# A change to a kernel

A Trainium2 kernel in Tile. Each change is traced through the code before it is run; then its result is given, and at the end why.

## The inputs

From the reference program:

~~~python
D_MODEL = 1024
BATCH = 1
SEQ = 512
DEPTH = 2
GRID_W = 64
CTX_LEN = 256
D_MIX = D_MODEL
F_GROUPS = 4
F_GROUP_DIM = 64
F_WIDTH = F_GROUPS * F_GROUP_DIM
MLA_HEADS = 8
QK_NOPE_DIM = 64
QK_ROPE_DIM = 32
V_HEAD_DIM = 64
MLA_WIDTH = MLA_HEADS * V_HEAD_DIM
Q_LORA_RANK = 256
KV_LORA_RANK = 128
CONV_WIDTH = D_MIX - F_WIDTH - MLA_WIDTH
CONV_KERNEL = 31
D_IN = F_WIDTH + Q_LORA_RANK + KV_LORA_RANK + QK_ROPE_DIM + 2 * CONV_WIDTH
SPLITS = (F_WIDTH,
          F_WIDTH + Q_LORA_RANK,
          F_WIDTH + Q_LORA_RANK + KV_LORA_RANK,
          F_WIDTH + Q_LORA_RANK + KV_LORA_RANK + QK_ROPE_DIM)
D_FF = 4 * D_MODEL
N_MOD = 6
ROPE_BASE = 10000.0
ROPE_AXIS_DIM = QK_ROPE_DIM // 2
ATTN_SCALE = (QK_NOPE_DIM + QK_ROPE_DIM) ** -0.5
Q_BLOCK = 128
EPS = 1e-6
kernel_name = "hybrid_fourier_mla_conformer_dit"
_drawn_inputs = setup_inputs
def setup_inputs(seed: int = 0) -> dict:
    key = jax.random.key(seed)
    ks = jax.random.split(key, 24)
    f32 = jnp.float32
    L = DEPTH
    def nrm(k, shape, scale):
        return jax.random.normal(k, shape, f32) * scale
    return {
        "x": nrm(ks[0], (BATCH, SEQ, D_MODEL), 1.0),
        "c": nrm(ks[1], (BATCH, D_MODEL), 1.0),
        "ctx": nrm(ks[2], (BATCH, CTX_LEN, D_MODEL), 1.0),
        "c_ctx": nrm(ks[3], (D_MODEL,), 1.0),
        "w_mod": nrm(ks[4], (L, D_MODEL, N_MOD * D_MODEL), 0.5 * D_MODEL ** -0.5),
        "b_mod": nrm(ks[5], (L, N_MOD * D_MODEL), 0.01),
        "norm1_g": 1.0 + nrm(ks[6], (L, D_MODEL), 0.05),
        "w_in": nrm(ks[7], (L, D_MODEL, D_IN), D_MODEL ** -0.5),
        "q_norm_g": 1.0 + nrm(ks[8], (L, Q_LORA_RANK), 0.05),
        "w_uq": nrm(ks[9], (L, Q_LORA_RANK, MLA_HEADS * (QK_NOPE_DIM + QK_ROPE_DIM)), Q_LORA_RANK ** -0.5),
        "kv_norm_g": 1.0 + nrm(ks[10], (L, KV_LORA_RANK), 0.05),
        "w_ukv": nrm(ks[11], (L, KV_LORA_RANK, MLA_HEADS * (QK_NOPE_DIM + V_HEAD_DIM)), KV_LORA_RANK ** -0.5),
        "w_fourier": nrm(ks[12], (L, F_WIDTH, F_WIDTH), F_WIDTH ** -0.5),
        "w_dw": nrm(ks[13], (L, CONV_KERNEL, CONV_WIDTH), CONV_KERNEL ** -0.5),
        "b_dw": nrm(ks[14], (L, CONV_WIDTH), 0.01),
        "conv_ln_g": 1.0 + nrm(ks[15], (L, CONV_WIDTH), 0.05),
        "conv_ln_b": nrm(ks[16], (L, CONV_WIDTH), 0.01),
        "w_pw2": nrm(ks[17], (L, CONV_WIDTH, CONV_WIDTH), CONV_WIDTH ** -0.5),
        "w_o": nrm(ks[18], (L, D_MIX, D_MODEL), D_MIX ** -0.5),
        "norm2_g": 1.0 + nrm(ks[19], (L, D_MODEL), 0.05),
        "w_mlp1": nrm(ks[20], (L, D_MODEL, D_FF), D_MODEL ** -0.5),
        "w_mlp2": nrm(ks[21], (L, D_FF, D_MODEL), D_FF ** -0.5),
        "final_norm_g": 1.0 + nrm(ks[22], (D_MODEL,), 0.05),
    }
def setup_inputs(seed=0):
    import zlib
    import numpy as np
    out = dict(_drawn_inputs(seed))
    spreads = {}
    factors = {'ctx': 5.358,
     'b_mod': 2.717,
     'norm1_g': 5.255,
     'q_norm_g': 8.0,
     'kv_norm_g': 8.0,
     'b_dw': 8.0,
     'conv_ln_g': 7.186,
     'conv_ln_b': 8.0}
    for name, (base, spread) in spreads.items():
        noise = np.random.default_rng([zlib.crc32(name.encode()), seed]).standard_normal(out[name].shape)
        drawn = base * np.exp(spread * noise) if base else spread * noise
        out[name] = __import__('jax').numpy.asarray(drawn.astype(out[name].dtype))
    for name, factor in factors.items():
        out[name] = (out[name] * factor).astype(out[name].dtype)
    return out
~~~

## The kernel

This version passes the check below. Parts that the changes do not touch are left out, as marked.

~~~python
import contextlib
import numpy as np
import concourse.bass as bass
import concourse.bacc as bacc
import concourse.tile as tile
from concourse import mybir
from concourse.bass_utils import run_bass_kernel_spmd
F32 = mybir.dt.float32
F32R = mybir.dt.float32r
BF16 = mybir.dt.bfloat16
AF = mybir.ActivationFunctionType
ALU = mybir.AluOpType
AX = mybir.AxisListType
PSUM = bass.MemoryType.PSUM
P = 128
D = 1024
KT = D // P
S = 512
C = 256
T = S + C
DEPTH = 2
H = 8
EPS = 1e-6
SCALE = 96.0 ** -0.5
DFF = 4096
TAPS = 31
PAD = TAPS // 2
HALF = S // 2 + 1
HCOL = HALF + 1
# ... lines 30 to 39 stand in the diff
               ("lng", 2), ("lnb", 2), ("wdw", 2 * TAPS)):
    for _l in range(DEPTH):
        _V[_n, _l] = (_nv, _w)
        _nv += _w
_V["gf", 0] = (_nv, 8)
_nv += 8
NV = _nv
POOL_TAPS = (12, 0)
EARLY_TAPS = (56, 60)
CONV_END = (6, 5)
ROWS = ("VVVVA", "VAVVA")
def body(tc, A, out):
    nc = tc.nc
    V, SC, PE, GP, SY = nc.vector, nc.scalar, nc.tensor, nc.gpsimd, nc.sync
    cnt = [0]
    def f(ap):
        return ap.bitcast(F32)
    def nm(s):
        cnt[0] += 1
        return f"{s}{cnt[0]}"
    def pool(name, **kw):
        cm = tc.tile_pool(name=nm(name), bufs=1, **kw)
        p = cm.__enter__()
        return p, lambda: cm.__exit__(None, None, None)
    cst, cst_close = pool("cst")
    wp, wp_close = pool("wp")
# ... lines 66 to 68 left out
    srow = dp.tile([1, 2, D], F32, name="srow")
    pvp = list(pool("pvp", space=PSUM))
    rot = [0]
    def ps():
        return psp.tile([P, 1024], F32, tag="ps", name=nm("ps"), bufs=2)
    def psb():
        return pvp[0].tile([P, 1024], F32, tag="pv", name=nm("pv"), bufs=1)
    def pst():
        return psp.tile([P, 512], F32, tag="tr", name=nm("tr"), bufs=2)
    def psr():
        rot[0] += 1
        return psb() if rot[0] % 3 == 0 else ps()
    def tmp(n=T):
        return tp.tile([P, T], F32, tag="t", name=nm("t"), bufs=4)[:, :n]
    def small(n):
        return tp.tile([P, 8], F32, tag="sm", name=nm("sm"), bufs=12)[:, :n]
# ... lines 85 to 90 left out
    mod = [[cst.tile([P, 48], F32, name=f"mod{l}{v}") for v in range(2)] for l in range(DEPTH)]
    av = [[cst.tile([P, 16], F32, name=f"av{l}{v}") for v in range(2)] for l in range(DEPTH)]
# ... lines 93 to 98 left out
    wcfg = {"raw": [(wp, 2)], "hl": [(wp, 2)], "i": 0}
    def load_w(src, n, dst=None, tag="hl", bufs=2):
        i = wcfg["i"]
        wcfg["i"] += 1
        rp, rb = wcfg["raw"][i % len(wcfg["raw"])]
        raw = rp.tile([P, 1024], F32, tag="raw", name=nm("raw"), bufs=rb)[:, :n]
        SY.dma_start(raw, src)
        if dst is None:
            dst, bufs = wcfg["hl"][i % len(wcfg["hl"])]
        w = dst.tile([P, 2, n], F32R, tag=tag, name=nm(tag), bufs=bufs)
        SC.activation(w[:, 0], raw, AF.Copy)
        GP.tensor_tensor(w[:, 1], raw, f(w[:, 0]), ALU.subtract)
        return w
    def mm(o, l, r, start, stop):
        PE.matmul(o, lhsT=l, rhs=r, start=start, stop=stop)
    def mm3(outs, whi, wlo, first, last):
        for o, ah, al in outs:
            mm(o, whi, ah, first, False)
            mm(o, whi, al, False, False)
        for o, ah, al in outs:
            mm(o, wlo, ah, False, last)
    def rstd_cols(sqs, nt, n):
        pt = pst()
        for t in range(nt):
            for i, sq in enumerate(sqs):
                mm(pt[:, 2 * t:2 * t + 2], sq[:, t * P:(t + 1) * P], ones, i == 0, i == len(sqs) - 1)
        var = small(nt)
        V.tensor_scalar(var, pt[:, 0:2 * nt:2], 1.0 / n, EPS, ALU.mult, ALU.add)
        rs = small(nt)
        GP.tensor_tensor(rs, var, mhalf[:, :nt], ALU.pow)
        return rs
    def bcast(rs, nt, pt):
        for t in range(nt):
            mm(pt[:, t * P:(t + 1) * P], rs[:, t:t + 1].to_broadcast([P, P]), ident, True, True)
        return pt
    def add_square(acc, src, first):
        if first:
            SC.activation(acc, src, AF.Square)
        else:
            s = tmp(acc.shape[-1])
            SC.activation(s, src, AF.Square)
            V.tensor_tensor(acc, acc, s, ALU.add)
    def set_a(l, w, v):
        V.scalar_tensor_tensor(av[l][v][:, 8 * w:8 * w + 8], mod[l][v][:, 24 * w + 8:24 * w + 16], 1.0,
                               vc("g1" if w == 0 else "g2", l), ALU.add, ALU.mult)
    segall = [(0, S, 0), (S, T, 1)]
    bg = []
    def tick():
        for g in list(bg):
            if next(g, 0) == 0:
                bg.remove(g)
    def norm_chain(xt, acc, seg, l, w, h):
        a, b, v = seg
        n = b - a
        rs = rstd_cols([q(a, b) for q in acc], n // P, D)
        yield 1
        bc = bcast(rs, n // P, pst())
        for k in range(KT):
            if k == KT // 2:
                yield 1
            t = tmp(n)
            V.scalar_tensor_tensor(t, xt(k, a, b), av[l][v][:, 8 * w + k:8 * w + k + 1], bc[:, :n],
                                   ALU.mult, ALU.mult)
            sh = mod[l][v][:, 24 * w + k:24 * w + k + 1]
            hi, lo = h(k, 0, a, b), h(k, 1, a, b)
# ... lines 164 to 203 stand in the diff
        rs = rstd_cols([q(a, b) for q in acc], n // P, D)
        yield 1
        bc = bcast(rs, n // P, pst())
        if a == 0:
            yield 1
        for k in range(KT):
            o = op.tile([P, n], F32, tag="o", name=nm("o"), bufs=8)
            V.scalar_tensor_tensor(o, xt(k, a, b), vc("gf", 0, k), bc[:, :n], ALU.mult, ALU.mult)
            SY.dma_start(out[:, k, a:b], o)
        yield 1
    def lin(ws, h, parts, hook=None):
        pts = [psr() for _ in ws]
        o0 = parts[0][0]
        for k in range(KT):
            for w, pt in zip(ws, pts):
                mm3([(pt[:, a - o0:b - o0], h(k, 0, a, b), h(k, 1, a, b)) for a, b, _ in parts],
                    w[:, 0, k * P:(k + 1) * P], w[:, 1, k * P:(k + 1) * P], k == 0, k == KT - 1)
            if hook is not None:
                hook(k)
        return pts
    def silu_(t, n):
        s = tmp(n)
        SC.activation(s, t, AF.Sigmoid)
        V.tensor_tensor(t, t, s, ALU.mult)
    def open_mods(nw):
# ... lines 229 to 238 stand in the diff
            V.tensor_tensor_reduce(j, w, c[:, v], 1.0, vc("bmod", l, g), ALU.mult, ALU.add, mod[l][v][:, g:g + 1])
    def start(h):
        cv = pool("cv", side="right")
        wk, wk_close = pool("wk", side="right")
        x0, x0_close = pool("x0", side="right")
        ws, ws_close = pool("ws", side="right")
        SY.dma_start(cpp, A["cpp"])
        silu_(cpp.rearrange("p a b -> p (a b)"), 2 * KT)
        xt = [x0.tile([P, T], F32, name=nm("x0")) for _ in range(KT)]
        acc = x0.tile([P, T], F32, name="sq0")
        bcs = x0.tile([P, T], F32, name="bcs")
        c = ws.tile([P, 2, D], F32, name="cb")
        for k in range(KT):
            SY.dma_start(xt[k][:, 0:S], A["x"][:, k, 0:S])
            add_square(acc[:, 0:S], xt[k][:, 0:S], k == 0)
            if k == 6:
                SY.dma_start(c, A["crow"].to_broadcast([P, 2, D]))
                for v in range(2):
                    for hf in range(2):
                        silu_(c[:, v, hf * 512:hf * 512 + 512], 512)
            if k == 3:
                SY.dma_start(vec, A["vec"])
                SY.dma_start(ident, A["ident"])
        SY.dma_start(srow, c[0:1])
        def row(a, b):
            n = b - a
            rs = rstd_cols([acc[:, a:b]], n // P, D)
            SC.activation(bcs[:, a:b], bcast(rs, n // P, pst())[:, :n], AF.Copy)
        def scale_x(k, v):
            a, b, _ = segall[v]
            if v or k in (0, 1, 2, 5):
                V.tensor_tensor(xt[k][:, a:b], xt[k][:, a:b], bcs[:, a:b], ALU.mult)
            else:
                with tc.issue_after(held[0]) if held[0] else contextlib.nullcontext():
                    GP.tensor_tensor(xt[k][:, a:b], xt[k][:, a:b], bcs[:, a:b], ALU.mult)
# ... lines 274 to 276 left out
        def put_h(k, v):
            a, b, _ = segall[v]
            m, hi, lo, hf = ms[k][v], h(k, 0, a, b), h(k, 1, a, b), xt[k][:, a:b]
            SC.activation(hf, hf, AF.Identity, bias=m[:, 0:1], scale=m[:, 2:3])
            SC.activation(hi, hf, AF.Copy)
            i = GP.tensor_tensor(lo, hf, f(hi), ALU.subtract).ins
            if v == 0:
                held[0] = i
        def put_mod(k, v, ww):
            m = ms[k][v]
            for i in range(2):
                j = ws.tile([P, D], BF16, tag="mj", name=nm("mj"), bufs=1)
                V.tensor_tensor_reduce(j, ww[i], c[:, v], 1.0, vc("bmod", 0, 8 * i + k), ALU.mult, ALU.add, m[:, i:i + 1])
            V.scalar_tensor_tensor(m[:, 2:3], m[:, 1:2], 1.0, vc("g1", 0, k), ALU.add, ALU.mult)
        pts = [ps(), ps(), psb(), pst()]
        dst = [pts[j // 2][:, j % 2 * 512:j % 2 * 512 + 512] for j in (0, 1, 2, 3, 6, 4, 5)]
        for k in range(KT):
            ms.append([x0.tile([P, 4], F32, name=nm("m0")) for _ in range(2)])
        def load_mod(k):
            ww[k] = []
            for i in range(2):
                ww[k].append(ws.tile([P, D], F32, tag="mw", name=nm("mw"), bufs=4))
# ... lines 299 to 338 left out
    def mixer(l, h, x_close, w0, ex_close, pag, cvp):
        last = l == DEPTH - 1
        nq = S if last else T
        seg = segall[:1] if last else segall
# ... lines 343 to 361 left out
        for ct in range(2):
            us.append([cv.tile([P, b - a + 2 * PAD], F32, name=nm("u")) for a, b, _ in seg])
# ... lines 364 to 366 left out
        def glu(ct, pa, pg, parts):
            o0 = parts[0][0]
# ... lines 369 to 376 left out
        def pair_ctx(js, pt):
            os = [pt[:, i * 512:i * 512 + C] for i in range(len(js))]
# ... lines 379 to 386 left out
        def kv_chain(sq, kg):
            rs = rstd_cols([sq], 6, P)
# ... lines 389 to 410 left out
        def q_chain(sqs):
            yield 1
            rs = rstd_cols(sqs, nq // P, 256)
# ... lines 414 to 422 left out
        def rope_key():
            raw = wp.tile([P, 1024], F32, tag="raw", name=nm("raw"), bufs=2)[:, :512]
            SY.dma_start(raw, A["wkr"][l])
            raw = raw.rearrange("p (k n) -> p k n", k=KT)
# ... lines 427 to 484 left out
        wcfg.update(raw=[(wp, 2)], hl=[(wp, 2)])
# ... lines 486 to 497 left out
        for t0 in range(0, ntok, 2):
            pt = psr()
            for t in range(t0, t0 + 2):
                o = pt[:, (t - t0) * 512:(t - t0) * 512 + 256]
                c0 = t * P
                for k in range(KT):
                    w = wz[k // 4]
                    r = slice((k % 4) * 256, (k % 4) * 256 + 256)
                    hi, lo = h(k, 0, c0, c0 + P), h(k, 1, c0, c0 + P)
# ... lines 507 to 510 left out
            src = pt.rearrange("p (t n) -> p t n", t=2)[:, :, 0:256]
# ... lines 512 to 518 left out
        def make_v():
            wv = kw.pop("v")
            for t in range(6):
# ... lines 522 to 527 left out
                if t % 2:
                    d, src = vt[:, t - 1:t + 1], pt.rearrange("p (t h n) -> p t h n", t=2, h=4)
                    SC.activation(d[:, :, :, 0], src, AF.Copy)
                    V.tensor_tensor(d[:, :, :, 1], src, f(d[:, :, :, 0]), ALU.subtract)
        def products(w, src, put):
            for cols in [[c] for c in w[2]] if pap else [w[2]]:
                o0 = cols[0][0]
                pt = pap[0].tile([P, 512], F32, tag="p1", name=nm("p1"), bufs=1) if pap else ps()
# ... lines 536 to 571 left out
        wf = wp.tile([P, 1024], F32, tag="raw", name=nm("wf"), bufs=2)[:, :512].rearrange("p (k n) -> p k n", k=2)
        SY.dma_start(wf, A["wf"][l])
        wab = []
        pt = psr()
# ... lines 576 to 578 left out
        for ab in range(2):
            w = unit().rearrange("p h n -> p (h n)")[:, :1024].rearrange("p (h k n) -> p h k n", h=2, k=2)
            src = pt[:, ab * 512:ab * 512 + 512].rearrange("p (k n) -> p k n", k=2)
# ... lines 582 to 585 left out
        for m in range(2):
            cs = slice(m * P, m * P + P)
            for t0, nt, tb, n, lst in ((0, 4, ztab, HCOL, abx),) + (() if last else ((4, 2, ctab, C, abc),)):
# ... lines 589 to 594 left out
                src = pt.rearrange("p (t n) -> p t n", t=2)[:, :, 0:n]
# ... lines 596 to 642 left out
        def conv_tail():
# ... lines 644 to 657 left out
            rs = rstd_cols(sqs, nq // P, 256)
# ... lines 659 to 686 left out
        at, at_close = pool("at")
# ... lines 688 to 715 left out
        def score(i):
# ... lines 717 to 719 left out
            k0 = ks[0][0]
            qc = slice(qt * P, qt * P + P)
            sc = ps() if k0 == 0 else pap[0].tile([P, 512], F32, tag="p1", name=nm("p1"), bufs=1)
# ... lines 723 to 732 left out
        def transposed(i):
# ... lines 734 to 736 left out
            k0 = keys(qt)[0][0] // P
            qc = slice(qt % 2 * P, qt % 2 * P + P)
            for ka, kb in ((0, 3), (3, 6)) if k0 == 0 else ((4, 6),):
# ... lines 740 to 742 left out
                src = tr[:, 0:(kb - ka) * P].rearrange("p (k q) -> p k q", q=P)
# ... lines 744 to 771 left out
        for i in range(nu + LAG):
# ... lines 773 to 791 left out
            if taps:
                with tc.issue_after(mark[0]):
# ... lines 794 to 798 left out
            if not taps and i == max(ic + 1, CONV_END[l]):
                bg.append(conv_tail())
            tick()
            if l == 0 and not cv_close and not gp:
                gp.extend(pool("gp", side="right"))
            if gp and i >= 12 and i % 6 == 0 and pieces:
                bg.append(gate_columns(pieces.pop(0)))
# ... lines 806 to 815 left out
    def unit():
        return hy.tile([P, 2, T], F32R, tag="y", name=nm("y"), bufs=KT)
    def h_of(tiles):
        return lambda k, hl, a, b: tiles[k][:, hl, a:b]
    h = h_of([unit() for _ in range(KT)])
    pag, cvp, w0, ex_close = start(h)
    x_close = None
    for l in range(DEPTH):
        last = l == DEPTH - 1
        nq = S if last else T
        whole = [(0, S, 0)] if last else [(0, S, 0), (S, T, 1)]
        parts = [(0, 256, 0), (256, 512, 0)] if last else whole
        Y = h_of(mixer(l, h, x_close, w0, ex_close, pag, cvp))
        if l == 0:
            rx, rx_close = pool("rx")
            acc = rx.tile([P, T], F32, name="acc")
            resx = [rx.tile([P, S], F32, name=f"resx{k}") for k in range(KT)]
            rc, rc_close = pool("rc")
            resc = [rc.tile([P, C], F32, name=f"resc{k}") for k in range(KT)]
            res = (resx, resc)
        wo = [load_w(A["wo"][l, m], 1024) for m in range(2)]
        if l == 0:
            def load_res(m):
                SY.dma_start(resx[m], A["x"][:, m, 0:S])
                SY.dma_start(resc[m], A["x"][:, m, S:T])
# ... lines 841 to 850 stand in the diff
            return resc[k][:, a - S:b - S] if a >= S else resx[k][:, a:b]
        sq_last, mark = {}, [None]
        sums = [lambda a, b: acc[:, a:b], lambda a, b, q=sq_last: q[a, b]]
        def update(pt, m, gate, cols, first, l=l):
            o0 = cols[0][0]
            for a, b, v in cols:
                r = res[v][m][:, a - S * v:b - S * v]
                mark[0] = V.scalar_tensor_tensor(r, pt[:, a - o0:b - o0],
                                                 mod[l][v][:, gate * 8 + m:gate * 8 + m + 1], r, ALU.mult, ALU.add).ins
                if first == "last":
                    sq_last[a, b] = tmp(b - a)
                    SC.activation(sq_last[a, b], r, AF.Square)
                elif first is not None:
                    add_square(acc[:, a:b], r, first)
        wo_mods = [24, 32, 25, 33, 26, 34, 27, 35, 28, 36, 29, 37, 30, 38, 31, 39]
        NW = KT - SPLIT[l]
        for m in range(KT):
            if m >= 2:
                wo.append(load_w(A["wo"][l, m], 1024))
                if l == 0:
                    load_res(m)
            cols = whole if m < NW else parts[:1]
            pt, = lin([wo[m]], Y, cols)
            update(pt, m, 2, cols, m == 0 if m < KT - 1 else "last")
            if mods:
                for _ in range(3 if m < NW else 1):
                    if wo_mods:
                        mod_group(modo, 0, wo_mods.pop(0))
        if mods:
            mwp_close()
# ... lines 881 to 896 stand in the diff
            w = wo[m] if m >= KT - nh else load_w(A["wo"][l, m], 1024)
            pt, = lin([w], Y, parts[1:])
            update(pt, m, 2, parts[1:], "last" if m == again[-1] else False)
            if i < 2:
                next(gens[0])
        next(gens[0], 0)
        bg.append(gens[1])
        hid = {}
        def put_hidden(ht, pt, cols):
            a, b = cols[0][0], cols[-1][1]
            r = tmp(b - a)
            SC.activation(r, pt[:, :b - a], AF.Relu)
            hf = tmp(b - a)
            mark[0] = V.scalar_tensor_tensor(hf, pt[:, :b - a], 0.0, r, ALU.max, ALU.mult).ins
            SC.activation(ht[:, 0, a:b], r, AF.Square)
            GP.tensor_tensor(ht[:, 1, a:b], hf, f(ht[:, 0, a:b]), ALU.subtract)
        todo = [(0, g) for g in range(40, 48)] + [(1, g) for g in range(48)] if mods else []
        def more_mods():
            if todo:
# ... lines 916 to 1062 stand in the diff
        else:
            for v in range(2):
                set_a(1, 0, v)
# ... lines 1066 to 1072 stand in the diff
            next(gens[1])
            next(gens[0])
            next(gens[1])
            op_close()
        wx_close()
        if mods:
            mods[2]()
        ml_close()
        wcfg.update(raw=[(wp, 2)], hl=[(wp, 2)], i=0)
        if not last:
            next(gens[0])
            bg.append(gens[1])
            x_close = rc_close
            cvp = pool("cv", side="right")
            ex, ex_close = pool("ex", side="right")
            wcfg.update(raw=[(wp, 2), (wp, 2), (ex, 1)], hl=[(wp, 2), (wp, 2), (ex, 1)], i=0)
            w0 = [load_w(A["wint"][i], 1024) for i in range(2)]
# ... lines 1090 to 1092 left out
def _hl(t):
# ... lines 1094 to 1096 left out
    hi = u.view(np.float32)
    return hi, (t - hi).astype(np.float32)
# ... lines 1099 to 1104 left out
def _dft_table(n, m):
    c, s = _dft(n, m)
    t = np.stack([np.stack(_hl(x)) for x in (c, s)])
    return t.reshape(2, 2, n // P, P, m).transpose(3, 2, 1, 0, 4)
def _constants():
# ... lines 1110 to 1121 left out
    r["tab"] = (np.stack([np.concatenate([one, tk]), np.concatenate([tk, one])], 1)
# ... lines 1123 to 1134 left out
def _cols(v):
    v = v.reshape(v.shape[:-1] + (v.shape[-1] // P, P))
    return np.moveaxis(v, -1, 0)
def _ktiles(w):
    k, n = w.shape
    return w.reshape(k // P, P, n).transpose(1, 0, 2).reshape(P, -1)
def _layout(i):
    r = dict(_constants())
    x = np.concatenate([i["x"][0], i["ctx"][0]]).T
    r["x"] = x.reshape(KT, P, T).transpose(1, 0, 2)
    cc = np.stack([i["c"][0], i["c_ctx"]])
    r["crow"] = cc.reshape(1, 2, D)
    wm = i["w_mod"]
    r["cpp"] = cc.reshape(2, KT, P).transpose(2, 1, 0)
    r["wmodg"] = wm[0, :, 2048:3072].reshape(KT, P, 4, 256).transpose(2, 1, 0, 3)
    r["wmodT"] = wm.transpose(0, 2, 1).reshape(DEPTH, 48, P, D)
    vec = np.zeros((P, NV), np.float32)
    def put(n, l, a):
        o, w = _V[n, l]
        vec[:, o:o + w] = a.reshape(P, w)
    for l in range(DEPTH):
# ... lines 1156 to 1158 left out
        put("wdw", l, i["w_dw"][l].reshape(TAPS, 2, P).transpose(2, 1, 0))
    put("gf", 0, _cols(i["final_norm_g"]))
    r["vec"] = vec
    wkr, winz, wuq, wkn, wv, wf, wpw, wo, w1, w2 = ([] for _ in range(10))
    sw = np.concatenate([np.arange(16, 32), np.arange(0, 16)])
    for l in range(DEPTH):
# ... lines 1165 to 1167 left out
        if l == 0:
            r["win0"] = np.concatenate(win, 1).reshape(KT, P, 7 * P)
        else:
            r["wint"] = np.stack([_ktiles(a) for a in win])
        wkr.append(_ktiles(np.concatenate([w[:, kr:kr + 32], w[:, kr + sw]], 1)))
        winz.append(np.stack([_ktiles(w[k * 512:k * 512 + 512, 0:256]) for k in range(2)]))
        u = i["w_uq"][l].reshape(256, H, 96)
        heads = []
        for h in range(H):
            no, ro, rs = u[:, h, :64], u[:, h, 64:], u[:, h, 64 + sw]
            heads.append(_ktiles(np.concatenate([no, ro, rs] if h % 2 == 0 else [ro, rs, no], 1)))
        wuq.append(np.stack(heads))
        kv = i["w_ukv"][l].reshape(P, H, P)
        wkn.append(kv[:, :, :64].reshape(P, 512))
        wv.append(np.stack([kv[:, 4 * p:4 * p + 4, 64:].reshape(P, 256) for p in range(2)]))
        wf.append(i["w_fourier"][l].reshape(2, P, 256).transpose(1, 0, 2))
        wpw.append(_ktiles(i["w_pw2"][l]))
# ... lines 1185 to 1197 stand in the diff
                 ("wpw", wpw), ("wo", wo), ("w1", w1), ("w2", w2)):
        r[n] = np.stack(v)
    return {k: np.ascontiguousarray(v, dtype=np.float32) for k, v in r.items()}
def kernel(**inputs):
    ins = _layout({k: np.asarray(v) for k, v in inputs.items()})
    nc = bacc.Bacc("TRN2", target_bir_lowering=False, num_devices=1)
    aps = {n: nc.dram_tensor(f"in_{n}", a.shape, F32, kind="ExternalInput").ap() for n, a in ins.items()}
    out = nc.dram_tensor("out_y", (P, KT, S), F32, kind="ExternalOutput").ap()
    with tile.TileContext(nc) as tc:
        body(tc, aps, out)
    r = run_bass_kernel_spmd(nc, [{f"in_{n}": a for n, a in ins.items()}], core_ids=[0])
    y = np.asarray(r.results[0]["out_y"])
    return np.ascontiguousarray(y.transpose(1, 0, 2).reshape(D, S).T)[None]
~~~

## The check

Each version is built for the chip and then run in the instruction-level simulator with its race detector on. The run must end, and the outputs must be finite and agree with the reference within bounds. A version can fail by a data race, a semaphore race, a deadlock, NaN or inf, wrong values, a read of memory that it has not written, or a refusal by the build. The simulator fills memory that was never written with NaN and refuses most reads of bytes that still belong to an earlier tile. Tile gives a tile its slot at its first write; tiles of one tag take their slots in the order in which the code first writes them, while other ready work may be reordered; a deadlock over slots is found when the kernel is built. The race detector takes semaphore waits and drains, with what follows from them, as order. Queue order serves between TensorE's matmuls and transposes, except in the row-tile case below; on another engine it does not order a compute instruction's write after an earlier compute instruction's read, whatever the distance. It also counts as data races, when nothing orders them, two engines on one PSUM bank and 32-partition quadrant, reads included; two matmuls from different row tiles of one tiling mode into one bank and quadrant; and two Pool instructions in which different Q7 cores both read or both write the same 16 partitions, the cores being counted from each operand's start partition. A wait on an engine's compute instruction covers its earlier compute instructions. Most reads of SBUF or PSUM bytes last written under another tensor's name are refused, padding included.

## Change 1, to the kernel above

~~~diff
--- before.py
+++ after.py
@@ -30,10 +30,10 @@
 FC = 4
 NCH = DFF // (FC * P)
 NPAIR = DFF // (2 * P)
-NPRE = 6
 SPLIT = (3, 3)
-WINO = (False, True)
-_PAIRED = [j + NPAIR * e for j in range(NPAIR) for e in range(2)]
+FIRST = (2, 4)
+LOW = ("PVPP", "PVPP")
+OPT = {'sw': 1}
 _V = {}
 _nv = 0
 for _n, _w in (("bmod", 48), ("g1", 8), ("g2", 8), ("qg", 2), ("kvg", 1), ("bdw", 2),
@@ -164,40 +164,6 @@
             SC.activation(hi, t, AF.Identity, bias=sh)
             V.scalar_tensor_tensor(lo, t, sh, f(hi), ALU.add, ALU.subtract)
         yield 1
-    anchor = [None, None]
-    def forms_chain(half, xt, acc, seg, l, fb, ft, keep):
-        a, b, v = seg
-        n = b - a
-        rs = rstd_cols([q(a, b) for q in acc], n // P, D)
-        yield 1
-        bc = bcast(rs, n // P, pst())
-        def scaled(k):
-            t = tmp(n)
-            V.scalar_tensor_tensor(t, xt(k, a, b), av[l][v][:, 8 + k:9 + k], bc[:, :n], ALU.mult, ALU.mult)
-            return t, mod[l][v][:, 24 + k:25 + k]
-        for k in range(KT) if half == 0 else ():
-            if k == 4:
-                yield 1
-            t, sh = scaled(k)
-            SC.activation(fb[k][:, 0], t, AF.Identity, bias=sh)
-            V.scalar_tensor_tensor(fb[k][:, 1], t, sh, f(fb[k][:, 0]), ALU.add, ALU.subtract)
-            GP.tensor_tensor(keep[:, k], f(fb[k][:, 0]), f(fb[k][:, 1]), ALU.add)
-        for kk in range(4) if half == 1 else ():
-            if kk:
-                yield 1
-            tt = f(unit()).rearrange("p h n -> p (h n)")[:, :5 * n].rearrange("p (t n) -> p t n", t=5)
-            b12 = tmp(n)
-            for k, d in ((kk, b12), (kk + 4, tt[:, 4])):
-                t, sh = scaled(k)
-                SC.activation(d, t, AF.Identity, bias=sh)
-            for d, x, y in ((0, b12, keep[:, kk]), (2, tt[:, 4], b12), (1, tt[:, 4], tt[:, 0]),
-                            (3, keep[:, kk + 4], tt[:, 1])):
-                V.tensor_tensor(tt[:, d], x, y, ALU.subtract)
-            anchor[0] = SC.activation(ft[kk][:, 0], tt, AF.Copy).ins
-            lo = (GP, V)[kk % 2].tensor_tensor(ft[kk][:, 1], tt, f(ft[kk][:, 0]), ALU.subtract).ins
-            if kk % 2 == 0:
-                anchor[1] = lo
-        yield 1
     def out_chain(xt, acc, seg, op):
         a, b, _ = seg
         n = b - a
@@ -229,10 +195,14 @@
         p, close = pool("bc")
         c = p.tile([P, 2, D], F32, name=nm("cb"))
         SY.dma_start(c, srow.to_broadcast([P, 2, D]))
-        return p, c, close, nw, p
+        return p, c, close, nw, None
     def mod_group(o, l, g, nv=2):
         p, c, _, nw, mp = o
-        w = mp.tile([P, D], F32, tag="mw", name=nm("mw"), bufs=nw)
+        if mp is None:
+            i = wcfg["i"]
+            wcfg["i"] += 1
+            mp, nw = wcfg["raw"][i % len(wcfg["raw"])]
+        w = mp.tile([P, D], F32, tag="mw" if mp is not wp and o[4] else "raw", name=nm("mw"), bufs=nw)
         SY.dma_start(w, A["wmodT"][l, g])
         j = p.tile([P, D], BF16, tag="mj", name=nm("mj"), bufs=1)
         for v in range(nv):
@@ -841,10 +811,10 @@
             load_res(0)
             load_res(1)
         ml, ml_close = pool("ml")
-        wcfg.update(raw=[(ml, 3)], hl=[(wp, 2)] if WINO[l] else [(ml, 2), (wp, 2)], i=0)
+        wcfg.update(raw=[(ml, 2), (wp, 2)], hl=[(ml, 2), (wp, 2)], i=0)
         mods = None
         if l == 0:
-            mods = open_mods(1)
+            mods = open_mods(0)
             mwp, mwp_close = pool("mwp")
             modo = mods[:3] + (4, mwp)
         def rescols(k, a, b):
@@ -881,16 +851,9 @@
         for v in range(len(whole)):
             set_a(l, 1, v)
         h2p, h2_close = pool("h2")
-        if WINO[l]:
-            n2 = nq // 2
-            kp, kp_close = pool("kp")
-            fb = [h2p.tile([P, 2, n2], F32R, name=nm("fb")) for _ in range(KT)]
-            ft = [h2p.tile([P, 2, 5, n2], F32R, name=nm("ft")) for _ in range(4)]
-            keep = kp.tile([P, KT, n2], F32, name=nm("keep"))
-            gens = [forms_chain(hf, rescols, sums, c, l, fb, ft, keep) for hf, c in enumerate(parts)]
-        else:
-            h2 = h_of([h2p.tile([P, 2, nq], F32R, name=nm("h2")) for _ in range(KT)])
-            gens = [norm_chain(rescols, sums, c, l, 1, h2) for c in parts]
+        h2t = [h2p.tile([P, 2, nq], F32R, name=nm("h2")) for _ in range(KT)]
+        h2 = h_of(h2t)
+        gens = [norm_chain(rescols, sums, c, l, 1, h2) for c in parts]
         nh = sum(b for _, b in wcfg["hl"])
         again = sorted(range(NW, KT), key=lambda m: m < KT - nh)
         for i, m in enumerate(again):
@@ -916,147 +879,190 @@
                 ll, g = todo.pop(0)
                 with tc.issue_after(mark[0]):
                     mod_group(mods, ll, g, 2 if ll == 0 or g < 16 else 1)
-        def phase_a(c, half):
-            ts = hid.setdefault(c, [])
-            if c + half == 0:
-                w2 = [load_w(A["w1"][l, j], 1024) for j in range(2)]
-                ts += [unit() for j in range(2)]
-                for i, p in enumerate(parts):
-                    pts = lin(w2, h2, [p], hook=(lambda k: tick() if k in (1, 4, 5) else None) if i == 0 else None)
-                    for j in range(2):
-                        put_hidden(ts[j], pts[j], [p])
-            while len(ts) < 2 * half + 2:
-                pt, = lin([load_w(A["w1"][l, c * FC + len(ts)], 1024)], h2, whole)
-                ts.append(unit())
-                put_hidden(ts[-1], pt, whole)
-                more_mods()
-        def down(c, w, mi, cols):
-            pt = psr()
-            o0 = cols[0][0]
-            for k in range(FC):
-                r = slice(k * 256 + mi * P, k * 256 + mi * P + P)
-                ht = hid[c][k]
-                mm3([(pt[:, a - o0:b - o0], ht[:, 0, a:b], ht[:, 1, a:b]) for a, b, _ in cols],
-                    w[:, 0, r], w[:, 1, r], k == 0, k == FC - 1)
-            return pt
-        FORM = {1: lambda kk: (fb[kk][:, 0], fb[kk][:, 1]), 2: lambda kk: (fb[kk + 4][:, 0], fb[kk + 4][:, 1])}
-        for i, q in ((5, 0), (6, 1), (7, 2), (4, 3), (3, 4)):
-            FORM[i] = lambda kk, q=q: (ft[kk][:, 0, q], ft[kk][:, 1, q])
-        def block(src, eng=GP):
-            w = ml.tile([P, 2, 512], F32R, tag="hs", name=nm("hs"), bufs=4)
+        def first_pairs():
+            ws = [load_w(A["w1"][l, j], 1024) for j in range(FIRST[l])]
+            ts = [unit() for _ in range(FC)]
+            for i, (a, b, v) in enumerate(parts):
+                pts = [psr() for _ in range(0, len(ws), 2)]
+                os = [pts[j // 2][:, j % 2 * 512:j % 2 * 512 + b - a] for j in range(len(ws))]
+                for k in range(KT):
+                    for w, o in zip(ws, os):
+                        mm3([(o, h2(k, 0, a, b), h2(k, 1, a, b))], w[:, 0, k * P:k * P + P], w[:, 1, k * P:k * P + P],
+                            k == 0, k == KT - 1)
+                    if i == 0 and k in (1, 4, 5):
+                        tick()
+                for t, o in zip(ts, os):
+                    put_hidden(t, o, [(a, b, v)])
+            for j in range(len(ws), FC):
+                pt, = lin([load_w(A["w1"][l, j], 1024)], h2, whole)
+                put_hidden(ts[j], pt, whole)
+            hid[0] = ts
+            while bg:
+                tick()
+        def down(c, jobs, cols):
+            o0, n = cols[0][0], cols[-1][1] - cols[0][0]
+            if n <= 512:
+                pts = [psr() for _ in range(0, len(jobs), 2)]
+                os = [pts[j // 2][:, j % 2 * 512:j % 2 * 512 + n] for j in range(len(jobs))]
+            else:
+                os = [psr()[:, :n] for _ in jobs]
+            for k0 in range(0, FC, 2):
+                for (w, mi), o in zip(jobs, os):
+                    for k in range(k0, k0 + 2):
+                        r = slice(k * 256 + mi * P, k * 256 + mi * P + P)
+                        ht = hid[c][k]
+                        mm3([(o[:, a - o0:b - o0], ht[:, 0, a:b], ht[:, 1, a:b]) for a, b, _ in cols],
+                            w[:, 0, r], w[:, 1, r], k == 0, k == FC - 1)
+            return os
+        n2 = nq // 2 if last else S // 2
+        ua, ub = slice(0, n2), slice(n2, 2 * n2)
+        ft = []
+        def make_forms(kk):
+            ra, rb, t, t3 = tmp(2 * n2), tmp(2 * n2), tmp(3 * n2), tmp(n2)
+            for x, hk in ((ra, h2t[kk]), (rb, h2t[kk + 4])):
+                GP.tensor_tensor(x, f(hk[:, 0, 0:2 * n2]), f(hk[:, 1, 0:2 * n2]), ALU.add)
+            t1, t2, t4 = (t[:, q * n2:q * n2 + n2] for q in range(3))
+            for d, x, y in ((t1, ra[:, ub], ra[:, ua]), (t3, rb[:, ub], ra[:, ub]), (t2, rb[:, ub], t1),
+                            (t4, rb[:, ua], t2)):
+                V.tensor_tensor(d, x, y, ALU.subtract)
+            for d, x in ((ft[kk][:, :, 0:3 * n2], t), (h2t[kk][:, :, ub], t3)):
+                SC.activation(d[:, 0], x, AF.Copy)
+                V.tensor_tensor(d[:, 1], x, f(d[:, 0]), ALU.subtract)
+        FORM = {1: lambda kk: (h2t[kk], ua), 2: lambda kk: (h2t[kk + 4], ua), 3: lambda kk: (h2t[kk + 4], ub),
+                4: lambda kk: (ft[kk], slice(2 * n2, 3 * n2)), 5: lambda kk: (ft[kk], ua),
+                6: lambda kk: (ft[kk], ub), 7: lambda kk: (h2t[kk], ub)}
+        def block(src, e):
+            n = src.shape[-1]
+            w = ml.tile([P, 2, 1024], F32R, tag="hl", name=nm("hl"), bufs=2)[:, :, :n]
             SC.activation(w[:, 0], src, AF.Copy)
-            eng.tensor_tensor(w[:, 1], src, f(w[:, 0]), ALU.subtract)
+            (V if e == "V" else GP).tensor_tensor(w[:, 1], src, f(w[:, 0]), ALU.subtract)
             return w
-        def load_pair(p, i):
-            raw = ml.tile([P, 2, 512], F32, tag="raw", name=nm("raw"), bufs=3)
-            SY.dma_start(raw, A["w1"][l, 2 * p + i].rearrange("p (k n) -> p k n", k=2))
-            return raw
+        def raw_w(src):
+            i = wcfg["i"]
+            wcfg["i"] += 1
+            p, b = wcfg["raw"][i % len(wcfg["raw"])]
+            w = p.tile([P, 1024], F32, tag="raw", name=nm("raw"), bufs=b)
+            SY.dma_start(w, src)
+            return w
         def product(i, w, o):
             for kk in range(4):
-                hi, lo = FORM[i](kk)
+                t, c = FORM[i](kk)
                 r = slice(kk * P, kk * P + P)
-                mm3([(o, hi, lo)], w[:, 0, r], w[:, 1, r], kk == 0, kk == 3)
+                mm3([(o, t[:, 0, c], t[:, 1, c])], w[:, 0, r], w[:, 1, r], kk == 0, kk == 3)
+        def plain(w, o):
+            for k in range(KT):
+                r = slice(k % 4 * P, k % 4 * P + P)
+                mm3([(o, h2(k, 0, S, T), h2(k, 1, S, T))], w[k // 4][:, 0, r], w[k // 4][:, 1, r], k == 0, k == KT - 1)
         def put(ht, src, r, a):
             n = r.shape[-1]
             SC.activation(ht[:, 0, a:a + n], r, AF.Square)
             GP.tensor_tensor(ht[:, 1, a:a + n], src, f(ht[:, 0, a:a + n]), ALU.subtract)
-        def relu2(s, parts):
+        def relu2(s, *parts):
             r = tmp(s.shape[-1])
             SC.activation(r, s, AF.Relu)
             mark[0] = V.scalar_tensor_tensor(s, s, 0.0, r, ALU.max, ALU.mult).ins
             for c, ht, a in parts:
                 put(ht, s[:, c], r[:, c], a)
-        def first_products(p, p1, s, pt):
-            raw = load_pair(p, 0)
-            pt.append(psr())
-            a, b = pt[-1][:, 0:n2], pt[-2][:, 512:512 + n2]
-            product(1, block(raw[:, 0]), a)
-            SC.activation(p1, a, AF.Copy)
-            product(2, block(raw[:, 1], V), b)
-            V.tensor_tensor(s, b, p1, ALU.add)
-        def pair(p, pre=None):
-            r1, r2 = load_pair(p, 0), load_pair(p, 1)
-            sw = ml.tile([P, 3, 512], F32, tag="sw", name=nm("sw"), bufs=1)
+        ka, kb = slice(0, 512), slice(512, 1024)
+        prep = {}
+        def prepare(p):
+            r1, r2 = raw_w(A["w1"][l, 2 * p]), raw_w(A["w1"][l, 2 * p + 1])
+            sw = ml.tile([P, 1024], F32, tag="sw", name=nm("sw"), bufs=OPT["sw"])
+            V.tensor_tensor(sw[:, kb], r2[:, ka], r2[:, kb], ALU.add)
+            V.tensor_tensor(sw[:, ka], sw[:, kb], r1[:, ka], ALU.subtract)
+            wa = block(r1, LOW[l][0])
+            prep[p] = r1, r2, sw, wa
+        def pair(p):
+            q = len(parts) > 1 and not last
+            e = LOW[l]
+            if p not in prep:
+                prepare(p)
+            r1, r2, sw, wa = prep.pop(p)
+            wb = block(sw, e[1])
             ht = [unit(), unit()]
-            V.tensor_tensor(sw[:, 0], r2[:, 0], r2[:, 1], ALU.add)
-            V.tensor_tensor(sw[:, 1], sw[:, 0], r1[:, 0], ALU.subtract)
-            V.tensor_tensor(sw[:, 2], r1[:, 1], sw[:, 1], ALU.subtract)
-            V.tensor_tensor(r2[:, 0], r1[:, 0], r2[:, 0], ALU.subtract)
-            src = {1: (r1[:, 0], GP), 6: (sw[:, 1], V), 5: (sw[:, 0], GP), 7: (r2[:, 0], V), 2: (r1[:, 1], GP),
-                   3: (sw[:, 2], V), 4: (r2[:, 1], GP)}
-            at = {1: (0, 0), 7: (0, 1), 6: (1, 0), 2: (1, 1), 5: (2, 0), 3: (2, 1), 4: (3, 0)}
-            pt, o = {}, {}
-            p1, c11 = pre or (tmp(n2), tmp(n2))
-            uvw, s = tmp(3 * n2), tmp(3 * n2)
-            u, v, w = (uvw[:, q * n2:q * n2 + n2] for q in range(3))
-            c12, c21, c22 = (s[:, q * n2:q * n2 + n2] for q in range(3))
-            sums = [("u", 6, "p1", u, p1), ("w", 5, "u", w, u), ("c22", 7, "w", c22, w), ("v", 7, "u", v, u),
-                    ("c11", 2, "p1", c11, p1), ("c12", 3, "w", c12, w), ("c21", 4, "v", c21, v)]
-            done = {"p1", "c11"} if pre else set()
-            for i in ((1, 6, 5, 7, 2, 3, 4) if not pre else (6, 5, 7, 3, 4)):
-                ti, h = at[i]
-                if ti not in pt:
-                    pt[ti] = psr() if ti < 3 else pst()
-                o[i] = pt[ti][:, h * 512:h * 512 + n2]
-                product(i, block(*src[i]), o[i])
-                done.add(i)
-                if i == 1:
-                    SC.activation(p1, o[1], AF.Copy)
-                    done.add("p1")
-                for name, j, k, d, x in sums:
-                    if name not in done and j in done and k in done:
-                        V.tensor_tensor(d, o[j], x, ALU.add)
-                        done.add(name)
-                        if name == "c11":
-                            relu2(c11, [(slice(0, n2), ht[0], 0)])
-                if pre and len(done) == 4:
-                    relu2(c11, [(slice(0, n2), ht[0], 0)])
-            relu2(s, [(slice(0, n2), ht[0], n2), (slice(n2, 3 * n2), ht[1], 0)])
-            return ht
-        def phase_w(c, half):
-            if c + half == 0:
-                st = [f(unit()).rearrange("p h n -> p (h n)")[:, :6 * n2].rearrange("p (t n) -> p t n", n=n2)
-                      for _ in range(2)]
-                pt = [psr()]
-                for p in range(NPRE):
-                    pre[p] = [st[p // 3][:, p % 3 * 2 + q] for q in range(2)]
-                    first_products(p, *pre[p], pt)
-                    for _ in range((1, 2, 2, 0, 0, 0)[p]):
-                        tick()
-                while bg:
-                    tick()
-            p = 2 * c + half
-            hid.setdefault(c, []).extend(pair(p, pre.pop(p, None)))
-        pre = {}
-        phase = phase_w if WINO[l] else phase_a
-        phase(0, 0)
-        phase(0, 1)
-        if WINO[l]:
-            kp_close()
-        for c in range(NCH - 1):
+            hid.setdefault(p // 2, []).extend(ht)
+            V.tensor_tensor(r1[:, ka], r1[:, ka], r2[:, ka], ALU.subtract)
+            V.tensor_tensor(r1[:, kb], r1[:, kb], sw[:, ka], ALU.subtract)
+            p1, c11, uvw, s = tmp(n2), tmp(n2), tmp(3 * n2), tmp(3 * n2)
+            u, v, w = (uvw[:, i * n2:i * n2 + n2] for i in range(3))
+            c22, c12, c21 = (s[:, i * n2:i * n2 + n2] for i in range(3))
+            def two():
+                pt = psr()
+                return pt[:, 0:n2], pt[:, 512:512 + n2]
+            o1, o2 = two()
+            product(1, wa[:, :, ka], o1)
+            SC.activation(p1, o1, AF.Copy)
+            product(2, wa[:, :, kb], o2)
+            V.tensor_tensor(c11, o2, p1, ALU.add)
+            if q:
+                oc = pst()[:, 0:C]
+                plain([wa[:, :, ka], wa[:, :, kb]], oc)
+            wc = block(r1, e[2])
+            o6, o5 = two()
+            product(6, wb[:, :, ka], o6)
+            V.tensor_tensor(u, o6, p1, ALU.add)
+            relu2(c11, (slice(0, n2), ht[0], 0))
+            if q:
+                put_hidden(ht[0], oc, segall[1:])
+            product(5, wb[:, :, kb], o5)
+            V.tensor_tensor(w, o5, u, ALU.add)
+            wd = block(r2 if q else r2[:, kb], e[3])
+            o7, o3 = two()
+            product(7, wc[:, :, ka], o7)
+            V.tensor_tensor(c22, o7, w, ALU.add)
+            V.tensor_tensor(v, o7, u, ALU.add)
+            if p + 1 < NPAIR:
+                prepare(p + 1)
+            product(3, wc[:, :, kb], o3)
+            V.tensor_tensor(c12, o3, w, ALU.add)
+            o4 = psr()
+            product(4, wd[:, :, kb if q else ka], o4[:, 0:n2])
+            V.tensor_tensor(c21, o4[:, 0:n2], v, ALU.add)
+            relu2(s, (slice(0, n2), ht[1], n2), (slice(n2, 2 * n2), ht[0], n2), (slice(2 * n2, 3 * n2), ht[1], 0))
+            if q:
+                plain([wd[:, :, ka], wd[:, :, kb]], o4[:, 512:512 + C])
+                put_hidden(ht[1], o4[:, 512:512 + C], segall[1:])
+        def load_down(c, mp):
+            return load_w(A["w2"][l, c, mp], 1024, wp)
+        def downs(c, mps, ws):
+            more_mods()
+            more_mods()
+            jobs = [(w, mi) for w in ws for mi in range(2)]
+            for (_, mi), mp, o in zip(jobs, [mp for mp in mps for _ in range(2)], down(c, jobs, whole)):
+                update(o, 2 * mp + mi, 5, whole, None)
+        first_pairs()
+        if last:
+            fm, fm_close = pool("fm")
+            ft += [fm.tile([P, 2, 3 * n2], F32R, name=nm("ft")) for _ in range(4)]
+        else:
+            ft += [unit() for _ in range(4)]
+        ws = [load_down(0, mp) for mp in range(2)]
+        for mp in range(4):
+            make_forms(mp)
+            downs(0, [mp], [ws[mp] if mp < 2 else load_down(0, mp)])
+        for c in range(1, NCH):
             for half in range(2):
-                wcfg["raw"] = [(ml, 3)]
-                phase(c + 1, half)
-                if WINO[l]:
-                    wcfg["raw"] = [(wp, 2)]
-                for mp in range(2 * half, 2 * half + 2):
-                    with contextlib.ExitStack() as st:
-                        if WINO[l] and c == 0 and mp < 2:
-                            for a in anchor:
-                                st.enter_context(tc.issue_after(a))
-                        w = load_w(A["w2"][l, c, mp], 1024)
-                    for mi in range(2):
-                        update(down(c, w, mi, whole), 2 * mp + mi, 5, whole, None)
-                    more_mods()
+                if half and not last and c < NCH - 1:
+                    ws = [load_down(c, mp) for mp in range(2)]
+                pair(2 * c + half)
+                if last and c > 1:
+                    for mp in range(2 * half, 2 * half + 2):
+                        downs(c - 1, [mp], [load_down(c - 1, mp)])
+            if not last and c < NCH - 1:
+                for mp in range(4):
+                    downs(c, [mp], [ws[mp] if mp < 2 else load_down(c, mp)])
+        if last:
+            fm_close()
         c = NCH - 1
         h2_close()
         wx, wx_close = pool("wx")
         w = load_w(A["w2"][l, c, 0], 1024, wp)
-        for mi in range(2):
-            update(down(c, w, mi, whole), mi, 5, whole, mi == 0)
+        for mi, o in enumerate(down(c, [(w, 0), (w, 1)], whole)):
+            update(o, mi, 5, whole, mi == 0)
         ws = [load_w(A["w2"][l, c, mp], 1024, wx, "wx", 3) for mp in range(1, 4)]
         for m in range(2, KT):
-            update(down(c, ws[m // 2 - 1], m % 2, parts[:1]), m, 5, parts[:1], "last" if m == KT - 1 else False)
+            o, = down(c, [(ws[m // 2 - 1], m % 2)], parts[:1])
+            update(o, m, 5, parts[:1], "last" if m == KT - 1 else False)
         if last:
             op, op_close = pool("op")
             gens = [out_chain(rescols, sums, p, op) for p in parts]
@@ -1066,7 +1072,8 @@
             h = h_of([unit() for _ in range(KT)])
             gens = [norm_chain(rescols, sums, p, 1, 0, h) for p in parts]
         for m in range(2, KT):
-            update(down(c, ws[m // 2 - 1], m % 2, parts[1:]), m, 5, parts[1:], "last" if m == KT - 1 else False)
+            o, = down(c, [(ws[m // 2 - 1], m % 2)], parts[1:])
+            update(o, m, 5, parts[1:], "last" if m == KT - 1 else False)
             if m in (4, 6):
                 next(gens[0])
         if last:
@@ -1185,13 +1192,7 @@
         w = i["w_o"][l].reshape(KT, P, D)[[0, 1, 2, 3, 4, 6, 7, 5]].reshape(D, D)
         wo.append(np.stack([_ktiles(w[:, m * P:(m + 1) * P]) for m in range(KT)]))
         a, b = i["w_mlp1"][l], i["w_mlp2"][l]
-        if WINO[l]:
-            w1.append(np.stack([a[:, m * P:(m + 1) * P].reshape(2, 4, P, P).transpose(0, 2, 1, 3).reshape(2, P, 512)
-                                for m in _PAIRED]).reshape(NPAIR, 2, 2, P, 512).transpose(0, 1, 3, 2, 4)
-                      .reshape(DFF // P, P, 1024))
-            b = b.reshape(DFF // P, P, D)[_PAIRED].reshape(DFF, D)
-        else:
-            w1.append(np.stack([_ktiles(a[:, m * P:(m + 1) * P]) for m in range(DFF // P)]))
+        w1.append(np.stack([_ktiles(a[:, m * P:(m + 1) * P]) for m in range(DFF // P)]))
         w2.append(np.stack([np.stack([_ktiles(b[c * 512:(c + 1) * 512, m * 256:(m + 1) * 256])
                                       for m in range(4)]) for c in range(NCH)]))
     for n, v in (("wkr", wkr), ("winz", winz), ("wuq", wuq), ("wkn", wkn), ("wv", wv), ("wf", wf),
~~~

### Trace

**Step 1. Hunks in order.**
- Constants: `NPRE`, `WINO`, `_PAIRED` go; `FIRST`, `LOW`, `OPT` arrive.
- `forms_chain` and `anchor` go.
- `open_mods` returns `None` as its pool; `mod_group` then takes a "raw" slot from `wcfg["raw"]`.
- `wcfg`: raw and hl both become `[(ml, 2), (wp, 2)]`.
- `h2t`: eight `[P, 2, nq]` tiles in both layers; `kp`, `fb`, `keep` go.
- MLP body: `first_pairs`, `down` over jobs, `make_forms`, `prepare`, `pair`, `downs`, new loop; tags hl, raw, sw, t, y, ps, pv, tr.
- Tail: `down` returns a list.
- `_layout`: w1 in plain `_ktiles`, w2 unpermuted.

**Step 2. Constants and removed names.** Are `WINO`, `_PAIRED`, `kp_close` or `anchor` still read? Every printed use lies in a removed line. `NPAIR` = 16 stays for `if p + 1 < NPAIR`. The unprinted lines cannot be checked.

**Step 3. `mod_group`.** `modo` carries `mwp`, so its tag stays "mw" with 4 buffers. With `mods`, `o[4]` is None, the tag is "raw", the shape `[P, 1024]` and the bufs 2, which matches `load_w`. Are gate columns 40..47 ready before `update(..., 5, ...)`? `downs(0,[0])` calls `more_mods()` twice, giving g = 40 and 41, then updates m = 0 and 1; mp = 3 gives 46 and 47. There are 4 + 6×4 = 28 calls, so 56 mods, equal to the 8 + 48 in `todo`; none is left when `set_a(1, 0, v)` runs.

**Step 4. wo slots.** wo[2]..wo[7] take i = 0..5: ml, wp, ml, wp, ml, wp. ml ends with 4 and 6, wp with 5 and 7. `again` is 5, 6, 7, all at least KT − nh = 4 and still held.

**Step 5. Space.** ml is raw 8 + hl 16 + sw 4 = 28 KiB, against 28 before in layer 0 and 34 in layer 1. Layer 1 h2 is 32 plus fm 24, so 56, where fb 16 + ft 40 + keep 8 stood. bc loses its 4 KiB mw buffer. Nothing grows in the printed sums.

**Step 6. `first_pairs`.** Layer 0: two weights, one `psr`, outputs of 512 columns, one bank each; the second part uses 256. Layer 1: four weights fill ml 2 + wp 2, with two `psr` tiles. Is part 1 of h2 written before it is read? `gens[1]` is in `bg`; the ticks at k = 1, 4, 5 emit rs, k<4 and k≥4 during part 0, ahead of part 1's matmuls. `gens[0]` was advanced three times earlier, which ends its writes. The remaining two layer 0 tiles go through `lin` over `whole`.

**Step 7. Forms.** With A the weights and B the halves of h2: t1 = B12−B11, t3 = B22−B12, t2 = B22−t1, t4 = B21−t2. `ft[kk]` holds t1, t2, t4; `h2t[kk]` columns 256:512 become t3. Is B12 needed afterwards? `FORM` 1, 2 and 3 read B11, B21, B22; `plain` reads columns 512:768 only. `first_pairs` is earlier in code, so Tile tracks that write-after-read. The rb source `h2t[kk + 4]` is never overwritten for kk 0..3. `make_forms` takes four "t" tiles of four slots: ra, rb, t, t3 in order of first write, and none needs a fifth.

**Step 8. Products.** `prepare` makes sw kb = A21+A22 and ka = S1−A11 from the unmodified r1. `pair` then makes r1 ka = A11−A21 and kb = A12−S2. wa is emitted before those writes, so its ACT and Pool readers are tracked predecessors. wb gives products 6 and 5, wc 7 and 3, wd 4. Sums: u = P1+P6, w = u+P5, c22 = w+P7, v = u+P7, c12 = w+P3, c21 = v+P4, where t4 carries the sign. c11 = P1+P2. The placement `(0,n2)`→ht[1] at n2, then ht[0] at n2, then ht[1] at 0, agrees. Context columns come from `plain` with raw r1 before its change, held in wa, and with unmodified r2 in wd. Each ht is written over 0:768 in layer 0 and 0:512 in layer 1.

**Step 9. Layout.** `_ktiles` puts k-tile k at columns 128k, so ka is k 0..3 and kb 4..7. Tiles 2p and 2p+1 append to `hid[p // 2]`, matching unpermuted w2 rows 4c..4c+3.

**Step 10. ml "hl", two slots.** Order: wa, wb, wc, wd, then wa of p+1. wc waits for products 1 and 2 and the plain; wd for product 5, earlier in code. Does wa' close a cycle? It waits for wc's last reader, product 3, which comes after `prepare(p + 1)` in code. Product 3 needs wc and its PSUM tile, already taken by o7; neither depends on wa'. The ACT reads behind wa' wait on PE, and PE does not wait on them for product 3. No cycle.

**Step 11. raw and wp "hl".** r1 and r2 take consecutive i, so one ml and one wp slot; held across `downs`, they leave one in each pool for mods and `load_down`. Slots come from a free pool, so the held one does not block the other. sw(p) is last read by wb and the r1 update, before sw(p+1). Two `ws` take wp hl; `load_down(c,2)` follows `downs` of ws[0].

**Step 12. "t" and "y".** In a pair the first writes run p1, c11, uvw, r, (r', hf), s, r, (r', hf). p1 is freed after u, which precedes `relu2(c11)`; c11 and r free after `put`. hf and s then find slots with uvw held, at most four live. Units: layer 0 has 4 ft + 4 hid; the next pair waits for `downs(c)`, already emitted. Layer 1: hid[c−1] 4 + hid[c] 4, ft in `fm`. At the tail ft is free, so next-layer h takes four units, then hid[7]'s after the last update.

**Step 13. PSUM.** Each `two()` places its groups at columns 0 and 512, separate 2 KiB banks; o4 and its plain likewise, oc in `pst`. The Trainium skill, PSUM page, says a first matmul clears written bits for its whole bank, so interleaved groups would clash only in a shared bank. `down` with n = 768 gives one `psr` per job, with segments in two banks; n ≤ 512 gives one bank per job. Jobs in `downs` are two, within the three `psr` tiles. Reader and writer engines on one bank are ordered by Tile's bank tracking.

**Step 14. Operand legality.** Each `V.tensor_tensor` has one PSUM input. GpSimd instructions name only SBUF, among others r1, r2, ra, rb, s, and hf in `put_hidden`. F32R halves are written by ACT and V or Pool as F32R.

**Step 15. Tail and loops.** Layer 0 runs downs for c = 1..6, layer 1 downs(c−1) for c = 2..7; c = 7 is left for the tail in both, with chunk 0 earlier. `o, = down(...)` unpacks one job. `fm_close`, then `h2_close` is LIFO.

**Step 16. Weighing.** No fault was found. The riskiest new access is the t3 overwrite of `h2t[kk]` columns; `FORM[7]` alone reads them, and `first_pairs` with the ra reads precedes them. What remains is slot order around wa' and the precision of seven products in layer 0, as layer 1 used already. The forecast is a pass.

Verdict before the run: it passes the check (chance of passing: 82 in 100).

### Result

The version passed the check.

## Why change 1 passed

A near version read memory that it had not written, or went out of bounds:

~~~text
RuntimeError: Attempt to read data for sbuf tensor mod00_79 (id: 12) accessed memory that's uninitialized
~~~

From that version to this one (the hunks that bear on the fault; 4 others are left out):

~~~diff
--- before.py
+++ after.py
@@ -897,5 +897,4 @@
                 pt, = lin([load_w(A["w1"][l, j], 1024)], h2, whole)
                 put_hidden(ts[j], pt, whole)
-                more_mods()
             hid[0] = ts
             while bg:
@@ -1017,12 +1023,12 @@
                 plain([wd[:, :, ka], wd[:, :, kb]], o4[:, 512:512 + C])
                 put_hidden(ht[1], o4[:, 512:512 + C], segall[1:])
-            more_mods()
         def load_down(c, mp):
             return load_w(A["w2"][l, c, mp], 1024, wp)
         def downs(c, mps, ws):
+            more_mods()
+            more_mods()
             jobs = [(w, mi) for w in ws for mi in range(2)]
             for (_, mi), mp, o in zip(jobs, [mp for mp in mps for _ in range(2)], down(c, jobs, whole)):
                 update(o, 2 * mp + mi, 5, whole, None)
-            more_mods()
         first_pairs()
         if last:
~~~

The easiest place to break was the MLP gate. `update(o, 2 * mp + mi, 5, whole, None)` reads column 40 + m of `mod[l][v]`, and in layer 0 columns 40 to 47 come only from `more_mods()`, one column for each call. `downs` now makes two calls before its two updates: `downs(0, [0])` writes 40 and 41 and then reads them, and `downs(0, [3])` writes 46 and 47. Layer 0 runs 28 `downs`, so 56 calls empty the 56 entries of `todo`, layer 1's columns included, before `set_a(1, 0, v)`.

The near version called `more_mods()` once per tile in the loop of `first_pairs`, two tiles since `FIRST[0]` is 2, once at the end of each `pair`, and once after the updates of each `downs`. Column 42 came after the first `downs`; the second then read 42 and 43, and 43 had no writer yet. The message names tensor `mod00_79`, which is `mod[0][0]`, but no column, so 43 is the likely one. The rule comes from the message and the code: most reads of what no earlier line has written are refused, this one included, and Tile orders a read only after writers already traced. The rest of the schedule holds too: for its slot `wa` of the next pair waits only for `product(3, ...)`, which depends on nothing behind it.

On a chip. No chip run of this version is shown, and a pass in the simulator leaves that open.

The trace in hindsight. Step 3 decided it: it asked whether gate columns 40 to 47 are ready before their updates, and closed that with `more_mods()` standing twice ahead of them. Recounted: 4 + 6×4 = 28 calls of `downs`, 56 columns, equal to 8 + 48 in `todo`. The slot, byte and bank counts also recompute. One sentence of step 14 is false as written: not each `V.tensor_tensor` has a PSUM input, since those on `sw`, on `r1` and in `make_forms` read only SBUF; at most one is what holds, and that is what the rule needs. Step 16 ranked the overwrite of `h2t[kk]` as the riskiest access, while the near version broke at the gate that step 3 had closed. The pass settles the doubt about slot order around the next `wa`, at the build, and, in the simulator, the one about the precision of seven products in layer 0. Step 2 rested partly on unprinted lines for the removed names.

To carry over. When work that fills a table one column at a time is moved between loops, count for each trip the columns already written against those that trip reads, and check that the filling call stands before the read in the code.
